# A change to a kernel

A Trainium2 kernel in Tile. Each change is traced through the code before it is run; then its result is given, and at the end why.

## The inputs

From the reference program:

~~~python
D_MODEL = 1024
BATCH = 1
SEQ = 1024
DEPTH = 1
DEC_BATCH = 8
DEC_SEQ = 1
PAST_LEN = 8192
PAGE_SIZE = 128
SSM_WIDTH = D_MODEL // 2
SSM_GROUP = 16
SSM_GROUPS = SSM_WIDTH // SSM_GROUP
SSM_STATE = 64
SGU_WIDTH = D_MODEL // 2
SGU_CHUNK = 128
SGU_HEADS = 4
SGU_HEAD_DIM = SGU_WIDTH // SGU_HEADS
D_FF = 4 * D_MODEL
PLE_DIM = 256
IN_COLS = SSM_WIDTH + 2 * SGU_WIDTH + 2 * D_MODEL
DN_ALPHA = float((2 * DEPTH) ** 0.25)
DN_BETA = float((8 * DEPTH) ** -0.25)
LN_EPS = 1e-5
kernel_name = "s5_gmlp_gated_hybrid_step"
_first_inputs = setup_inputs
_narrow_inputs = setup_inputs
~~~

The reference program's inputs, by name, type and shape:

~~~text
x_prompt: float32 [1, 1024, 1024]
x_sample: float32 [8, 1, 1024]
state_ssm_re: float32 [1, 8, 32, 64]
state_ssm_im: float32 [1, 8, 32, 64]
p_prompt: float32 [1, 1, 1024, 256]
p_sample: float32 [1, 8, 1, 256]
w_in: float32 [1, 1024, 3584]
b_in: float32 [1, 3584]
ssm_lambda_re: float32 [1, 32, 64]
ssm_lambda_im: float32 [1, 32, 64]
ssm_log_dt: float32 [1, 32]
ssm_b_re: float32 [1, 32, 64, 16]
ssm_b_im: float32 [1, 32, 64, 16]
ssm_c_re: float32 [1, 32, 16, 64]
ssm_c_im: float32 [1, 32, 16, 64]
ssm_d: float32 [1, 512]
w_glu: float32 [1, 512, 512]
b_glu: float32 [1, 512]
sgu_ln_g: float32 [1, 512]
sgu_ln_b: float32 [1, 512]
sgu_w: float32 [1, 4, 128, 128]
sgu_b: float32 [1, 4, 128]
w_branch_a: float32 [1, 512, 1024]
w_branch_b: float32 [1, 512, 1024]
w_out: float32 [1, 1024, 1024]
b_out: float32 [1, 1024]
ln1_g: float32 [1, 1024]
ln1_b: float32 [1, 1024]
w_up: float32 [1, 1024, 4096]
b_up: float32 [1, 4096]
w_down: float32 [1, 4096, 1024]
b_down: float32 [1, 1024]
w_ple: float32 [1, 256, 1024]
w_ple_gate: float32 [1, 1024, 1024]
b_ple_gate: float32 [1, 1024]
ln2_g: float32 [1, 1024]
ln2_b: float32 [1, 1024]
~~~

## The kernel

This version passes the check below. Parts that the changes do not touch are left out, as marked.

~~~python
from contextlib import ExitStack
import math
import numpy as np
import concourse.bass as bass
import concourse.tile as tile
from concourse import mybir
from concourse._compat import with_exitstack
F32 = mybir.dt.float32
F32R = mybir.dt.float32r
I32 = mybir.dt.int32
AF = mybir.ActivationFunctionType
ALU = mybir.AluOpType
PSUM = bass.MemoryType.PSUM
DRAM = bass.MemoryType.DRAM
D = 1024
SEQ = 1024
NS = 8
NTOK = SEQ + NS
NT = 3
TT = NTOK // NT
KD = D // 128
DFF = 4096
FB = DFF // 128
G = 32
ALPHA = float(2.0 ** 0.25)
# ... lines 26 to 31 stand in the diff
def _layout():
    n = 0
    for name, w in (
        ("b_ua", 4), ("b_ub", 4), ("b_v", 4), ("b_ga", 8), ("b_gb", 8), ("b_glu", 4), ("b_out", 8),
        ("ln1_g", 8), ("ln1_b", 8), ("b_up", FB), ("b_down", 8), ("b_pg", 8),
        ("ln2_g", 8), ("ln2_b", 8), ("lam_re", 16), ("lam_im", 16), ("log_dt", 16),
        ("ssm_d", 16), ("w00", 4), ("sb0", 4),
    ):
        _COLS[name] = (n, w)
        n += w
    return n
NVEC = _layout()
@with_exitstack
def hybrid_step_kernel(ctx: ExitStack, tc: tile.TileContext, i, o):
    nc = tc.nc
    V = nc.vector
    S = nc.scalar
# ... lines 49 to 60 stand in the diff
        return p.tile([128, NTOK] if shape is None else shape, dt, tag=tag, name=name or tag)
    def stt(eng, out, in0, sc, in1, op0, op1):
        eng.scalar_tensor_tensor(out=out, in0=in0, scalar=sc, in1=in1, op0=op0, op1=op1)
    def tt(eng, out, a, b, op):
        eng.tensor_tensor(out=out, in0=a, in1=b, op=op)
    def ts(eng, out, a, s1, s2, op0, op1):
        eng.tensor_scalar(out=out, in0=a, scalar1=s1, scalar2=s2, op0=op0, op1=op1)
    def ts1(eng, out, a, s1, op0):
        eng.tensor_scalar(out=out, in0=a, scalar1=s1, scalar2=None, op0=op0)
    vec = cpool.tile([128, NVEC], F32, tag="vec", name="vec")
    ident = cpool.tile([128, 128], F32, tag="ident", name="ident")
    ones = cpool.tile([128, 128], F32, tag="ones", name="ones")
    def col(name, j=0):
        n, _ = _COLS[name]
        return vec[:, n + j:n + j + 1]
    def cols(name):
        n, w = _COLS[name]
        return vec[:, n:n + w]
    def split(hi, lo, src, hi_eng="act"):
        if hi_eng == "act":
            S.activation(out=hi, in_=src, func=AF.Copy)
        else:
            V.tensor_copy(out=hi, in_=src)
        tt(V, lo, src, hi.bitcast(F32), ALU.subtract)
    def wsl(w, j):
        return (w[:, 0, j * 128:(j + 1) * 128], w[:, 1, j * 128:(j + 1) * 128])
    def mm3(out, ws, xs, t0, n, start=True, stop=True):
        last = len(ws) - 1
        for k in range(len(ws)):
            wh, wl = ws[k]
            xh, xl = xs[k]
            sl = slice(t0, t0 + n)
            T.matmul(out, wh, xh[:, sl], start=(start and k == 0), stop=False)
            T.matmul(out, wh, xl[:, sl], start=False, stop=False)
            T.matmul(out, wl, xh[:, sl], start=False, stop=(stop and k == last))
    def big():
        return psb.tile([128, 3, 512], F32, tag="big", name="big")
    def fv(ps):
        return ps[:, :, 0:TT]
    def f3(u):
        return u.rearrange("p (t n) -> p t n", t=NT)
    def mm_full(ws, xs, t0=0, n=NT):
        ps = big()
        last = len(ws) - 1
        for k in range(len(ws)):
            wh, wl = ws[k]
            ah, al = xs[k]
            for w_, x_, st_, sp_ in ((wh, ah, k == 0, False), (wh, al, False, False),
                                     (wl, ah, False, k == last)):
                for t in range(t0, t0 + n):
                    T.matmul(ps[:, t, 0:TT], w_, x_[:, t * TT:(t + 1) * TT], start=st_, stop=sp_)
        return ps
    class Stream:
        SPL, RAW = 3, 6
        def __init__(self):
            self.src, self.raw, self.tiles = [], {}, {}
            self.nd = self.ns = 0
        def dma(self, upto):
            while self.nd < len(self.src) and self.nd <= upto:
                raw = rawp.tile([128, 1024], F32, tag="raw", name="raw")
                nc.sync.dma_start(out=raw, in_=self.src[self.nd])
                self.raw[self.nd] = raw
                self.nd += 1
        def split(self, upto):
            while self.ns < len(self.src) and self.ns <= upto:
                self.dma(self.ns)
                w = hlp.tile([128, 2, 1024], F32R, tag="hl", name="hl")
                split(w[:, 0, :], w[:, 1, :], self.raw.pop(self.ns))
                self.tiles[self.ns] = w
                self.ns += 1
                self.dma(min(self.ns - 1 + 3, upto + 3))
        def get(self, idx):
            self.split(idx + self.SPL)
            return self.tiles.pop(idx)
    st = Stream()
    names = []
    def reg(name, ap):
        names.append(name)
        st.src.append(ap)
    for m in range(4):
        reg(("ua", m), i["w_ua"][m])
    for m in range(16):
        reg(("gate", m), i["w_gate"][m])
    for m in range(4):
        reg(("v", m), i["w_v"][m])
    for m in range(4):
        reg(("ub", m), i["w_ub"][m])
    for m in range(2):
        reg(("glu", m), i["w_glu"][m])
    for m in range(8):
        reg(("pab", m), i["w_pab"][m])
# ... lines 152 to 175 stand in the diff
    ud = [dram.tile([128, NTOK], F32, tag=f"ud{k}", name=f"ud{k}") for k in range(4)]
    yd = [dram.tile([128, NTOK], F32, tag=f"yd{k}", name=f"yd{k}") for k in range(4)]
    kp = [dram.tile([16, 8, 240], F32, tag=f"kp{k}", name=f"kp{k}") for k in range(4)]
    gd = [dram.tile([128, NTOK], F32, tag=f"gd{k}", name=f"gd{k}") for k in range(16)]
    xh = [unit(f"A{k}", F32R, name=f"xh{k}") for k in range(KD)]
    xl = [unit(f"A{8 + k}", F32R, name=f"xl{k}") for k in range(KD)]
    xs = list(zip(xh, xl))
    ssm_ctx = ExitStack()
    sp = ssm_ctx.enter_context(tc.tile_pool(name="ssm", bufs=1))
    sp2 = ssm_ctx.enter_context(tc.tile_pool(name="ssm2", bufs=2))
    xtags = ["O", "T", "M", "Y", "O", "T", "L", "Sst"]
    xn = [0]
    xraw = {}
    def dma_x(t, k0, n):
        tg = xtags[xn[0] % 8]
        raw = (sp2 if tg in "OT" else sp).tile([128, n, TT], F32, tag=tg, name="xraw")
        xn[0] += 1
        nc.sync.dma_start(out=raw, in_=i["xT"][k0:k0 + n, :, t * TT:(t + 1) * TT].rearrange("k p n -> p k n"))
        xraw[t, k0] = raw
    def split_x(t, k0, n):
        sl = slice(t * TT, (t + 1) * TT)
        for j in range(n):
            k = k0 + j
            split(xh[k][:, sl], xl[k][:, sl], xraw[t, k0][:, j, :], "act" if k % 2 else "dve")
    V.memset(ones, 1.0 / D)
    wps = pss.tile([128, 512], F32, tag="sm", name="wps")
    for _ in range(11):
        T.matmul(wps[:, 0:128], ones, ones, start=True, stop=True)
    w0 = rawp.tile([128, 1024], F32, tag="raw", name="raw")
    h0_ = hlp.tile([128, 2, 1024], F32R, tag="hl", name="hl")
    for k in range(2):
        c = slice(k * 512, (k + 1) * 512)
        dma_x(0, k, 1)
        nc.sync.dma_start(out=w0[:, c], in_=i["w_ua"][0][:, c])
    for k in range(2):
        c = slice(k * 512, (k + 1) * 512)
        V.tensor_copy(out=xh[k][:, 0:TT], in_=xraw[0, k][:, 0, :])
        S.activation(out=h0_[:, 0, c], in_=w0[:, c], func=AF.Copy)
        tt(V, xl[k][:, 0:TT], xraw[0, k][:, 0, :], xh[k][:, 0:TT].bitcast(F32), ALU.subtract)
        tt(V, h0_[:, 1, c], w0[:, c], h0_[:, 0, c].bitcast(F32), ALU.subtract)
    st.tiles[0] = h0_
# ... lines 217 to 232 left out
    def uw_sl(m, k):
        c0 = (k % 2) * 512 + m * 128
# ... lines 235 to 239 left out
    cur = [None, 3]
# ... lines 241 to 246 left out
        S.activation(out=ubuf[m][:, t * TT:(t + 1) * TT], in_=r, func=AF.Identity, bias=col("b_ua", m))
    def ua_kouter(t):
        sl = slice(t * TT, (t + 1) * TT)
        rr = [region(t, m) for m in range(4)]
        for k in range(KD):
            for m in range(4):
                wh, wl = uw_sl(m, k)
# ... lines 254 to 264 left out
    for m in range(4):
        r_ = region(1, m)
        mm3(r_, [uw_sl(m, k) for k in range(KD)], xs, TT, TT)
# ... lines 268 to 278 left out
    def sm(shape=(128, 16), dt=F32, tag=None):
        cnt[0] += 1
        return sp.tile(list(shape), dt, tag=tag or f"s{cnt[0]}", name=f"s{cnt[0]}")
# ... lines 282 to 302 left out
        V.tensor_copy(out=ki, in_=k)
# ... lines 304 to 357 left out
    V.reciprocal(out=den, in_=den)
# ... lines 359 to 398 left out
    V.tensor_copy(out=er[:, 1, :], in_=pwr[:, 8, :])
    V.tensor_copy(out=ei[:, 1, :], in_=pwi[:, 8, :])
# ... lines 401 to 408 left out
    def setup_dve(q):
# ... lines 410 to 412 left out
        for g2 in range(2):
            pr = slice(64 * g2, 64 * g2 + 64)
# ... lines 415 to 447 left out
        for ri, src in enumerate((car, nai)):
# ... lines 449 to 453 left out
        ps = pss.tile([128, 512], F32, tag="sm", name="kps")
# ... lines 455 to 460 left out
        S.activation(out=kz[:, :, 1:8, :], in_=psv[:, :, 1:8, :], func=AF.Copy)
# ... lines 462 to 468 left out
        Tt = sp2.tile([128, 8, 128], F32, tag="T", name="Tt")
# ... lines 470 to 476 left out
            ps = pss.tile([128, 512], F32, tag="sm", name="tps")
# ... lines 478 to 481 left out
    def load_u(q):
        U = sp2.tile([128, 8, UC], F32, tag="U", name="U")
        Uq[q] = U
        src = ud[q].rearrange("(g c) x -> c g x", g=8)
# ... lines 486 to 497 left out
    def ssm_S(q):
# ... lines 499 to 501 left out
        done = 0
        for n in (3, 3, 2):
            ps = pss.tile([128, 512], F32, tag="sm", name="sps")
# ... lines 505 to 539 left out
        V.tensor_copy(out=cr_[:, 0, :], in_=er[:, 8, :])
        V.tensor_copy(out=cr_[:, 1, :], in_=ei[:, 8, :])
# ... lines 542 to 552 left out
        V.tensor_copy(out=C[:, :, :, 1:17], in_=Lv[:, :, :, :, 7])
# ... lines 554 to 558 left out
        V.tensor_copy(out=outst[:, :, g8], in_=C[:, :, :, 16])
# ... lines 560 to 591 left out
    def ssm_y(q):
        Hst = stS[q // 2]
        Y = sp.tile([128, 8, HC], F32, tag="Y", name="Y")
        done = 0
        for n in (3, 3, 2):
            ps = pss.tile([128, 512], F32, tag="sm", name="yps")
# ... lines 598 to 605 left out
        dst = yd[q].rearrange("(g c) x -> c g x", g=8)
# ... lines 607 to 612 left out
    for mp in range(2):
# ... lines 614 to 622 left out
    def gate_tile(m, t):
        if t == 0:
            gps[m] = (W("gate", m), big())
        w, ps = gps[m]
        mm3(ps[:, t, 0:TT], [wsl(w, k) for k in range(KD)], xs, t * TT, TT)
        if t == NT - 1:
            sg = unit(f"T{m % 2}", name="sg")
            S.activation(out=f3(sg), in_=fv(ps), func=AF.Sigmoid,
                         bias=col("b_ga" if m < 8 else "b_gb", m % 8))
# ... lines 632 to 668 left out
    for slot in range(48):
# ... lines 670 to 674 left out
    pools["B"] = ctx.enter_context(tc.tile_pool(name="unitsB", bufs=1))
# ... lines 676 to 685 left out
    RS_K = -0.375 * C1 ** 5
    def rsqrt_(y, x, a, b):
        yi = y.bitcast(I32)
        V.tensor_scalar(out=yi, in0=x.bitcast(I32), scalar1=1, scalar2=None,
                        op0=ALU.logical_shift_right)
        ts(V, yi, yi, -1.0, 1595932665.0, ALU.mult, ALU.add)
        tt(V, a, y, y, ALU.mult)
        tt(V, b, a, x, ALU.mult)
        stt(V, y, b, -2.38924456, y, ALU.add, ALU.mult)
        tt(V, a, y, y, ALU.mult)
        tt(V, b, a, x, ALU.mult)
        stt(V, a, b, -RS_A, b, ALU.add, ALU.mult)
        stt(V, y, a, RS_B, y, ALU.add, ALU.mult)
# ... lines 699 to 708 left out
    def y_in(m):
        r_ = unit(f"T{m % 2}", name="yr")
        nc.sync.dma_start(out=r_, in_=yd[m])
        S.activation(out=yt[m][:, 0:SEQ].rearrange("p (n s j) -> p s n j", s=8, n=8),
                     in_=r_[:, 0:SEQ].rearrange("p (s n j) -> p s n j", s=8, n=8),
                     func=AF.Gelu_apprx_tanh)
        S.activation(out=yt[m][:, SEQ:NTOK], in_=r_[:, SEQ:NTOK], func=AF.Gelu_apprx_tanh)
# ... lines 716 to 718 left out
        ps = mm_full([wsl(w, k) for k in range(KD)], xs)
        u = unit(f"B{m}", name=f"vf{m}")
        S.activation(out=f3(u), in_=fv(ps), func=AF.Gelu_apprx_tanh, bias=col("b_v", m))
# ... lines 722 to 729 left out
        ps = pss.tile([128, 512], F32, tag="sm", name="vps")
# ... lines 731 to 733 left out
        S.activation(out=v, in_=ps[0:np_, :], func=AF.Copy)
        V.bn_stats(out=vst[0:np_, n, :], in_=v)
        V.bn_aggr(out=vmv[0:np_, n, :], in_=vst[0:np_, n, :])
# ... lines 737 to 755 left out
        ps = big()
# ... lines 757 to 773 left out
        ps = big()
# ... lines 775 to 793 left out
        S.activation(out=f3(ubt[m]), in_=fv(ps), func=AF.Gelu_apprx_tanh, bias=col("b_ub", m))
# ... lines 795 to 807 left out
    for m in range(4):
        if m % 2 == 0:
            w = W("glu", m // 2)
        ps = mm_full([wsl(w, 4 * (m % 2) + k) for k in range(4)], yhl)
        sg = unit(f"T{m % 2}", name="sg")
        S.activation(out=f3(sg), in_=fv(ps), func=AF.Sigmoid, bias=col("b_glu", m))
# ... lines 814 to 821 left out
    mg = []
# ... lines 823 to 843 left out
    def ln_steps(src, t0, n, total, tmpu, gname, bname, fin):
        sl = slice(t0, t0 + n)
        y = total[:, sl]
        a, b, x = (tmpu[:, k * TT:k * TT + n] for k in range(3))
        pm = pss.tile([128, 512], F32, tag="sm", name="mps")
        mean = pm[:, 0:n]
        T.matmul(mean, ones, total[:, sl], start=True, stop=True)
        for m in range(8):
            tt(V, src[m][:, sl], src[m][:, sl], mean, ALU.subtract)
            part, eng = ((y, P), (x, V))[m % 2]
            if m < 2:
                S.activation(out=part, in_=src[m][:, sl], func=AF.Square)
            else:
                sq = (a, b)[m % 2]
                S.activation(out=sq, in_=src[m][:, sl], func=AF.Square)
                tt(eng, part, part, sq, ALU.add)
            if m % 4 == 3:
                yield
        yield
        pv = pss.tile([128, 512], F32, tag="sm", name="vps")
        var = pv[:, 0:n]
        T.matmul(var, ones, y, start=True, stop=False)
        T.matmul(var, ones, x, start=False, stop=True)
        yield
        ts1(V, x, var, EPS, ALU.add)
        rsqrt_(y, x, a, b)
        yield
        for m in range(8):
            s_ = src[m][:, sl]
            stt(V, s_, s_, col(gname, m), y, ALU.mult, ALU.mult)
            S.activation(out=s_, in_=s_, func=AF.Identity, scale=RS_K, bias=col(bname, m))
            if fin is not None:
                fin(m, sl)
            if m % 4 == 3:
                yield
    def ln_last(src, t0, n, total, tmpu, gname, bname, fin, step_):
        sl = slice(t0, t0 + n)
        xs_ = [s_[:, sl] for s_ in src]
        a, b, x = (tmpu[:, k * TT:k * TT + n] for k in range(3))
        d2, dl = (tmpv[:, k * TT:k * TT + n] for k in range(2))
        y, ssq = total[:, sl], tmpv[:, 2 * TT:2 * TT + n]
        q4, q5, q6 = (tmpw[:, k * TT:k * TT + n] for k in range(3))
        if step_ < 7:
            if step_ == 4:
                pm = pss.tile([128, 512], F32, tag="sm", name="mps")
                T.matmul(pm[:, 0:n], ones5, y, start=True, stop=True)
                V.tensor_copy(out=dl, in_=pm[:, 0:n])
            for m in (range(5) if step_ == 4 else (step_,)):
                tt(V, xs_[m], xs_[m], dl, ALU.subtract)
                sq = (ssq, a, b, a, q4, q5, q6)[m]
                S.activation(out=sq, in_=xs_[m], func=AF.Square)
                if 0 < m < 4:
                    tt(P, ssq, ssq, sq, ALU.add)
                elif m > 4:
                    tt(V, q4, q4, sq, ALU.add)
            return
        pm = pss.tile([128, 512], F32, tag="sm", name="mps")
        pv = pss.tile([128, 512], F32, tag="sm", name="vps")
        tt(V, xs_[7], xs_[7], dl, ALU.subtract)
        S.activation(out=b, in_=xs_[7], func=AF.Square)
        for m in (5, 6):
            T.matmul(pm[:, 0:n], ones, xs_[m], start=(m == 5), stop=False)
        for k, sq in enumerate((ssq, q4)):
            T.matmul(pv[:, 0:n], ones, sq, start=(k == 0), stop=False)
        T.matmul(pm[:, 0:n], ones, xs_[7], start=False, stop=True)
        T.matmul(pv[:, 0:n], ones, b, start=False, stop=True)
        S.activation(out=d2, in_=pm[:, 0:n], func=AF.Square)
        S.activation(out=dl, in_=pm[:, 0:n], func=AF.Copy)
        stt(V, x, pv[:, 0:n], EPS, d2, ALU.add, ALU.subtract)
        for m in range(8):
            tt(P, xs_[m], xs_[m], dl, ALU.subtract)
        rsqrt_(y, x, a, b)
        for m in range(8):
            stt(V, xs_[m], xs_[m], col(gname, m), y, ALU.mult, ALU.mult)
            if m in (7,):
                ts(V, xs_[m], xs_[m], RS_K, col(bname, m), ALU.mult, ALU.add)
            else:
                S.activation(out=xs_[m], in_=xs_[m], func=AF.Identity, scale=RS_K, bias=col(bname, m))
            fin(m, sl)
    class Queue:
        def __init__(self):
            self.q = []
        def add(self, gen):
            self.q.append(gen)
        def pull(self, n=1):
            while n and self.q:
                try:
                    next(self.q[0])
                    n -= 1
                except StopIteration:
                    self.q.pop(0)
# ... lines 935 to 1109 stand in the diff
    def kslices(w, nm):
        k, n = w.shape
        return np.ascontiguousarray(
            w.reshape(k // 128, 128, n // 128, 128).transpose(2, 1, 0, 3)).reshape(n // 128, 128, k)
    def colv(v):
        return v.reshape(-1, 128).T
    d = {}
    def order(x):
        return x.reshape(8, 16, CH, -1).transpose(0, 2, 1, 3).reshape(SEQ, -1)
    xp = order(A["x_prompt"][0])
    X = np.concatenate([xp, A["x_sample"][:, 0, :]], axis=0)
    d["xT"] = np.ascontiguousarray(X.T).reshape(KD, 128, NTOK)
    pp = order(A["p_prompt"][0, 0])
    PP = np.concatenate([pp, A["p_sample"][0, :, 0, :]], axis=0)
    d["pT"] = np.ascontiguousarray(PP.T).reshape(2, 128, NTOK)
    w_in = A["w_in"][0]
    d["w_ua"] = w_in[:, 0:512].reshape(4, 2, 128, 512).transpose(0, 2, 1, 3).reshape(4, 128, 1024)
    d["w_ub"] = kslices(w_in[:, 512:1024], 4)
    d["w_v"] = kslices(w_in[:, 1024:1536], 4)
    d["w_gate"] = kslices(w_in[:, 1536:3584], 16)
    d["w_glu"] = kslices(A["w_glu"][0], 4).reshape(2, 2, 128, 512).transpose(0, 2, 1, 3).reshape(2, 128, 1024)
# ... lines 1131 to 1142 stand in the diff
    vec = np.zeros((128, NVEC), f)
    def put(name, v, rows=128):
        n, w = _COLS[name]
        vec[:rows, n:n + w] = v
    put("b_ua", colv(b_in[0:512]))
    put("b_ub", colv(b_in[512:1024]))
    put("b_v", colv(b_in[1024:1536]))
    put("b_ga", colv(b_in[1536:2560]))
    put("b_gb", colv(b_in[2560:3584]))
    put("b_glu", colv(A["b_glu"][0]))
    for n in ("b_out", "ln1_g", "ln1_b", "b_up", "b_down", "ln2_g", "ln2_b"):
        put(n, colv(A[n][0]))
    put("b_pg", colv(A["b_ple_gate"][0]))
    put("lam_re", sep(A["ssm_lambda_re"][0]))
    put("lam_im", sep(A["ssm_lambda_im"][0]))
    put("log_dt", sep(np.repeat(A["ssm_log_dt"][0][:, None], 64, axis=1)))
    put("ssm_d", A["ssm_d"][0].reshape(16, 2, 16).transpose(1, 2, 0).reshape(32, 16), 32)
    put("w00", A["sgu_w"][0][:, 0, 0][None, :])
    put("sb0", A["sgu_b"][0][:, 0][None, :])
    d["vec"] = vec
    def sepb(x):
        return x.reshape(16, 2, 64, 16).transpose(1, 2, 0, 3).reshape(128, 16, 16)
# ... lines 1165 to 1167 left out
    def seph(x):
        return x.reshape(NS, 16, 2, 64).transpose(2, 3, 1, 0).reshape(128, 16, NS)
# ... lines 1170 to 1172 left out
    perm = np.arange(128).reshape(16, 8).T.reshape(128)
    sb = A["sgu_b"][0][:, perm].reshape(512)
    bc = np.concatenate([A["sgu_ln_g"][0], A["sgu_ln_b"][0], sb])
    d["bcv"] = np.repeat(bc[None, :], 128, axis=0)
    wt = A["sgu_w"][0][:, perm][:, :, perm].transpose(2, 0, 1).reshape(128, 512)
    mask = np.tril(np.ones((128, 128), f))[perm][:, perm].T
    d["sgu_w"] = np.concatenate([wt, mask], axis=1)
    return {k: np.ascontiguousarray(v, dtype=f) for k, v in d.items()}
_OUTS = {"o_y": (KD, 128, NTOK), "o_state": (128, 2, 16), "o_sstate": (128, 2, 16, NS), "o_v": (NS, 512)}
# ... lines 1182 to 1201 left out
~~~

## The check

Each version is built for the chip and then run in the instruction-level simulator with its race detector on. The run must end, and the outputs must be finite and agree with the reference within bounds. A version can fail by a data race, a semaphore race, a deadlock, NaN or inf, wrong values, a read of memory that it has not written, or a refusal by the build. The simulator fills memory that was never written with NaN and refuses most reads of bytes that still belong to an earlier tile. Tile gives a tile its slot at its first write; tiles of one tag take their slots in the order in which the code first writes them, while other ready work may be reordered; a deadlock over slots is found when the kernel is built. The race detector takes semaphore waits and drains, with what follows from them, as order. Queue order serves between TensorE's matmuls and transposes, except in the row-tile case below; on another engine it does not order a compute instruction's write after an earlier compute instruction's read, whatever the distance. It also counts as data races, when nothing orders them, two engines on one PSUM bank and 32-partition quadrant, reads included; two matmuls from different row tiles of one tiling mode into one bank and quadrant; and two Pool instructions in which different Q7 cores both read or both write the same 16 partitions, the cores being counted from each operand's start partition. A wait on an engine's compute instruction covers its earlier compute instructions. Most reads of SBUF or PSUM bytes last written under another tensor's name are refused, padding included.

## Change 1, to the kernel above

~~~diff
--- before.py
+++ after.py
@@ -26,6 +26,8 @@
 EPS = 1e-5
 CH = 8
 NCH = SEQ // CH
+HF = NTOK // 2
+QT = HF // 2
 UC = NCH + 2 * NS
 HC = NCH + NS
 _COLS = {}
@@ -49,12 +51,13 @@
     P = nc.gpsimd
     T = nc.tensor
     cpool = ctx.enter_context(tc.tile_pool(name="const", bufs=1))
-    rawp = ctx.enter_context(tc.tile_pool(name="raw", bufs=3))
+    rawp = ctx.enter_context(tc.tile_pool(name="raw", bufs=4))
     hlp = ctx.enter_context(tc.tile_pool(name="hl", bufs=4))
     dram = ctx.enter_context(tc.tile_pool(name="dram", bufs=1, space=DRAM))
     ua_pool = ctx.enter_context(tc.tile_pool(name="unitsA", bufs=1))
     pss = ctx.enter_context(tc.tile_pool(name="pss", bufs=2, space=PSUM))
-    psb = ctx.enter_context(tc.tile_pool(name="psb", bufs=2, space=PSUM))
+    psb_ctx = ExitStack()
+    psb = psb_ctx.enter_context(tc.tile_pool(name="psb", bufs=2, space=PSUM))
     pools = {"A": ua_pool}
     def unit(tag, dt=F32, shape=None, name=None):
         p = pools["B"] if tag[0] == "B" else pools["A"]
@@ -152,24 +155,13 @@
     for p_ in range(2):
         for m in range(8):
             reg(("out", p_, m), i["w_out"][m])
-    for m in range(2):
-        reg(("ple", m), i["w_ple"][m])
-    for p_ in range(2):
-        for m in range(8):
-            reg(("pg", p_, m), i["w_pg"][m])
-    NG = FB // 4
-    for f in range(4):
-        reg(("up", f), i["w_up"][f])
-    for g in range(NG - 2):
-        reg(("up", 4 * g + 4), i["w_up"][4 * g + 4])
-        for mp in range(4):
-            reg(("down", g, mp), i["w_down"][g * 4 + mp])
-        for j in range(1, 4):
-            reg(("up", 4 * g + 4 + j), i["w_up"][4 * g + 4 + j])
-    for f in range(28, 32):
-        reg(("up", f), i["w_up"][f])
-    for m in range(4):
-        reg(("dl", m), i["w_dl"][m])
+    for m in range(8):
+        reg(("pg", 0, m), i["w_pg"][m])
+    PGO = (0, 4, 1, 5, 2, 6, 3, 7)
+    for j, m in enumerate(PGO):
+        if j % 4 == 0:
+            reg(("ple", j // 4), i["w_ple"][j // 4])
+        reg(("pg", 1, m), i["w_pg"][m])
     order = {n: k for k, n in enumerate(names)}
     def W(*name):
         return st.get(order[name])
@@ -935,175 +927,457 @@
         def drain(self):
             self.pull(1 << 30)
     lnq = Queue()
+    psb_ctx.close()
+    psq = ctx.enter_context(tc.tile_pool(name="psq", bufs=3, space=PSUM))
+    def region2():
+        return psq.tile([128, 2, 512], F32, tag="q", name="q")
+    def rv(ps):
+        return ps[:, :, 0:QT]
+    def h2(u):
+        return u.rearrange("p (j n) -> p j n", j=2)
+    def mm_half(ps, ws, xs_, start=True, stop=True):
+        last = len(ws) - 1
+        for k in range(len(ws)):
+            wh, wl = ws[k]
+            ah, al = xs_[k]
+            for w_, x_, st_, sp_ in ((wh, ah, start and k == 0, False), (wh, al, False, False),
+                                     (wl, ah, False, stop and k == last)):
+                for j in range(2):
+                    T.matmul(ps[:, j, 0:QT], w_, x_[:, j * QT:(j + 1) * QT], start=st_, stop=sp_,
+                             skip_group_check=True)
     pre = [unit(f"A{m}", name=f"pre{m}") for m in range(8)]
     ssum = unit("T0", name="ssum")
     tmpu = unit("T1", name="lnt")
     xtag = ["B12", "B17", "B18", "B19"]
     xrs = {}
     passes = [(p_, m) for p_ in range(2) for m in range(8)]
-    tiles = {0: (0, 1), 1: (1, 2)}
-    def mm_pass(ws, xs_, t0, n):
-        if n > 1:
-            return mm_full(ws, xs_, t0, n)[:, t0:t0 + n, 0:TT]
-        r_ = big()[:, 0, 0:TT]
-        mm3(r_, ws, xs_, t0 * TT, TT)
-        return r_.unsqueeze(1)
+    half = lambda p_: slice(p_ * HF, (p_ + 1) * HF)
+    quarter = lambda j: slice(j * QT, (j + 1) * QT)
     def load_xr(j):
         if j < len(passes):
             p_, m = passes[j]
-            t0, n = tiles[p_]
             xr = unit(xtag[j % 4], name="xr")
-            nc.sync.dma_start(out=xr[:, 0:n * TT], in_=i["xT"][m][:, t0 * TT:(t0 + n) * TT])
+            nc.sync.dma_start(out=xr[:, 0:HF], in_=i["xT"][m][:, half(p_)])
             xrs[j] = xr
+    b1tags = {(0, m): t_ for m, t_ in enumerate(
+        ["A12", "A13", "A14", "A15", "B8", "B9", "B10", "B11"])}
+    b1tags.update({(1, m): t_ for m, t_ in enumerate(
+        ["A8", "A9", "A10", "A11", "B0", "B1", "B2", "B3"])})
+    xb = {}
+    def x1_split(m, sl):
+        p_ = sl.start // HF
+        if (p_, m) not in xb:
+            xb[p_, m] = unit(b1tags[p_, m], F32R, [128, 2, HF], name=f"xb{p_}_{m}")
+        o_ = slice(sl.start - p_ * HF, sl.stop - p_ * HF)
+        u = xb[p_, m]
+        split(u[:, 0, o_], u[:, 1, o_], pre[m][:, sl], "act" if m % 2 else "dve")
+    def xops(tiles):
+        return [(u[:, 0, :], u[:, 1, :]) for u in tiles]
     load_xr(0)
     load_xr(1)
     for j, (p_, m) in enumerate(passes):
         w = W("out", p_, m)
         load_xr(j + 2)
-        t0, n = tiles[p_]
-        sl = slice(t0 * TT, (t0 + n) * TT)
-        xr = xrs.pop(j)[:, 0:n * TT]
+        sl = half(p_)
+        xr = xrs.pop(j)[:, 0:HF]
         S.activation(out=xr, in_=xr, func=AF.Identity, scale=ALPHA, bias=col("b_out", m))
-        ps = mm_pass([wsl(w, k) for k in range(KD)], mg, t0, n)
-        v3 = lambda u: u.rearrange("p (t n) -> p t n", n=TT)
-        tt(V, v3(pre[m][:, sl]), ps, v3(xr), ALU.add)
+        ps = region2()
+        mm_half(ps, [wsl(w, k) for k in range(KD)], [(a[:, sl], b[:, sl]) for a, b in mg])
+        tt(V, h2(pre[m][:, sl]), rv(ps), h2(xr), ALU.add)
         if m == 1:
             tt(P, ssum[:, sl], pre[0][:, sl], pre[1][:, sl], ALU.add)
         elif m > 1:
             tt(P if m < 7 else V, ssum[:, sl], ssum[:, sl], pre[m][:, sl], ALU.add)
         if p_ == 0 and m == 7:
-            lnq.add(ln_steps(pre, 0, TT, ssum, tmpu, "ln1_g", "ln1_b", None))
-            cur[1] = 3
+            for q in range(2):
+                lnq.add(ln_steps(pre, q * QT, QT, ssum, tmpu, "ln1_g", "ln1_b", x1_split))
         if p_ == 1:
-            lnq.pull(1)
+            lnq.pull(2)
+    lnq.drain()
+    for q in range(2, 4):
+        lnq.add(ln_steps(pre, q * QT, QT, ssum, tmpu, "ln1_g", "ln1_b", x1_split))
+    acctags = ["B4", "B5", "B6", "B7", "B13", "B14", "B15", "B16"]
     ph = []
     for k in range(2):
-        praw = unit(f"B{8 + k}", name=f"praw{k}")
+        praw = unit(acctags[6 + k], name=f"praw{k}")
         nc.sync.dma_start(out=praw, in_=i["pT"][k])
-        a, b = unit(f"A{12 + k}", F32R, name=f"ph{k}"), unit(f"A{14 + k}", F32R, name=f"pl{k}")
+        a, b = unit(xtag[2 * k], F32R, name=f"ph{k}"), unit(xtag[2 * k + 1], F32R, name=f"pl{k}")
         split(a, b, praw)
         ph.append((a, b))
-    x1tags = ["B0", "B1", "B2", "B3", "B4", "B5", "B6", "B7", "A8", "A9", "A10", "A11",
-              "B13", "B14", "B15", "B16"]
-    x1hl = [(unit(x1tags[2 * m], F32R, name=f"x1h{m}"), unit(x1tags[2 * m + 1], F32R, name=f"x1l{m}"))
-            for m in range(8)]
-    acctags = ["B10", "B11", "B8", "B9", "B12", "B17", "B18", "B19"]
     acc = [unit(acctags[m], name=f"acc{m}") for m in range(8)]
+    accd = [dram.tile([128, NTOK], F32, tag=f"accd{m}", name=f"accd{m}") for m in range(8)]
+    def pg(p_, m):
+        w = W("pg", p_, m)
+        ps = region2()
+        mm_half(ps, [wsl(w, k) for k in range(KD)], xops([xb[p_, k] for k in range(KD)]))
+        S.activation(out=h2(acc[m][:, half(p_)]), in_=rv(ps), func=AF.Sigmoid, bias=col("b_pg", m))
+    for m in range(8):
+        pg(0, m)
+        lnq.pull(3)
     lnq.drain()
-    def x1_split(m, sl):
-        split(x1hl[m][0][:, sl], x1hl[m][1][:, sl], pre[m][:, sl], "act" if m % 2 else "dve")
+    ttags = [["T0", "T1", "B4", "B13"], ["A0", "A4", "B5", "B14"], ["A1", "A5", "B6", "B15"],
+             ["A2", "A6", "B7", "B16"]]
+    acctags = ["B4", "B5", "B6", "B7", "B13", "B14", "B15", "B16"]
+    xq = {n: [None] * 4 for n in ("11", "21", "22", "T1", "T2", "T3", "T4")}
+    for k in range(4):
+        xq["11"][k], xq["21"][k], xq["22"][k] = xb[0, k], xb[0, k + 4], xb[1, k + 4]
+    def x1_comb(k):
+        b11, b12 = pre[k][:, half(0)], pre[k][:, half(1)]
+        b21, b22 = pre[k + 4][:, half(0)], pre[k + 4][:, half(1)]
+        tt(V, b11, b12, b11, ALU.subtract)
+        tt(V, b12, b22, b12, ALU.subtract)
+        tt(V, b22, b22, b11, ALU.subtract)
+        tt(V, b21, b21, b22, ALU.subtract)
+        for n, src, tg in zip(("T1", "T2", "T3", "T4"), (b11, b22, b12, b21), ttags[k]):
+            u = unit(tg, F32R, [128, 2, HF], name=f"x{n}_{k}")
+            split(u[:, 0, :], u[:, 1, :], src, "act" if n in ("T1", "T3") else "dve")
+            xq[n][k] = u
+    for j, m in enumerate(PGO):
+        if j % 4 == 0:
+            wp = W("ple", j // 4)
+        pg(1, m)
+        for p_ in range(2):
+            ps = region2()
+            mm_half(ps, [wsl(wp, 2 * (j % 4) + k) for k in range(2)],
+                    [(a[:, half(p_)], b[:, half(p_)]) for a, b in ph])
+            tt(V, h2(acc[m][:, half(p_)]), h2(acc[m][:, half(p_)]), rv(ps), ALU.mult)
+        stt(V, acc[m], pre[m], ALPHA, acc[m], ALU.mult, ALU.add)
+        nc.sync.dma_start(out=accd[m], in_=acc[m])
+        if j % 2:
+            x1_comb(m - 4)
+    PROD = {"P1": "11", "P2": "21", "P3": "22", "P4": "T4", "P5": "T1", "P6": "T2", "P7": "T3"}
+    hd = [dram.tile([7, 2, 128, HF], F32, tag=f"hd{k}", name=f"hd{k}") for k in range(8)]
+    HD = {"11": 0, "21": 1, "22": 2, "T1": 3, "T3": 4, "T2": 5, "T4": 6}
+    C5 = slice(0, 512)
+    D5 = slice(512, 1024)
+    UPO = [("P1", 0, C5), ("P5", 0, D5), ("P6", 1, C5), ("P3", 1, D5), ("P7", 2, C5), ("P2", 2, D5),
+           ("P4", 3, D5)]
+    NP = FB // 2
+    wq = {}
+    done = [0]
+    def raw_():
+        return rawp.tile([128, 1024], F32, tag="raw", name="raw")
+    def hl_():
+        return hlp.tile([128, 2, 1024], F32R, tag="hl", name="hl")
+    upr = {}
+    def up_prep(n):
+        p, t = n // 4, n % 4
+        if t == 0:
+            ra, rb, rc, rd = (raw_() for _ in range(4))
+            upr[p] = (ra, rb, rc, rd)
+            nc.sync.dma_start(out=ra[:, C5], in_=i["w_up"][p][:, C5])
+            nc.sync.dma_start(out=rd, in_=i["w_up"][p + NP])
+            nc.sync.dma_start(out=rc[:, D5], in_=i["w_up"][p][:, D5])
+        ra, rb, rc, rd = upr[p]
+        if t == 0:
+            tt(V, ra[:, D5], rd[:, C5], rd[:, D5], ALU.add)
+        elif t == 1:
+            tt(V, rb[:, C5], ra[:, D5], ra[:, C5], ALU.subtract)
+            tt(V, rb[:, D5], rc[:, D5], rb[:, C5], ALU.subtract)
+        elif t == 2:
+            tt(V, rc[:, C5], ra[:, C5], rd[:, C5], ALU.subtract)
+        w = hl_()
+        c = D5 if t == 3 else slice(0, 1024)
+        split(w[:, 0, c], w[:, 1, c], (ra, rb, rc, rd)[t][:, c])
+        wq[n] = w
+    def up_ahead(n):
+        while done[0] < 4 * NP and done[0] <= n:
+            up_prep(done[0])
+            done[0] += 1
+    free = ["A3", "A7"] + [b1tags[1, k] for k in range(4)] + xtag
+    ptags, htags = free[0:2], (free[2:6], free[6:10])
+    def up_pair(p):
+        tg = htags[p % 2]
+        hA, hB, tA, tB = (unit(tg[k], F32, [128, 2, HF], name=nm)
+                          for k, nm in enumerate(("hA", "hB", "tA", "tB")))
+        pu = unit(ptags[0], F32, [128, 2, HF], name="pu")
+        p5 = unit(ptags[1], F32, [128, 2, HF], name="p5")[:, 0]
+        p1s, u2s = pu[:, 0], pu[:, 1]
+        b1, b2 = col("b_up", p), col("b_up", p + NP)
+        a, c, b = region2(), region2(), region2()
+        ps = {"P1": a, "P6": a, "P7": a, "P4": a, "P5": c, "P3": c, "P2": b}
+        for nm, t, cs_ in UPO:
+            up_ahead(4 * p + t + 3)
+            w = wq[4 * p + t]
+            c0 = cs_.start
+            mm_half(ps[nm], [(w[:, 0, c0 + 128 * k:c0 + 128 * k + 128],
+                              w[:, 1, c0 + 128 * k:c0 + 128 * k + 128]) for k in range(4)],
+                    xops(xq[PROD[nm]]), start=nm in ("P1", "P5", "P2"))
+            r_ = rv(ps[nm])
+            if nm == "P1":
+                S.activation(out=h2(p1s), in_=r_, func=AF.Copy)
+            elif nm == "P5":
+                S.activation(out=h2(p5), in_=r_, func=AF.Copy)
+            elif nm == "P6":
+                S.activation(out=h2(u2s), in_=r_, func=AF.Copy)
+            elif nm == "P3":
+                stt(V, h2(hA[:, 1]), r_, b1, h2(u2s), ALU.add, ALU.add)
+            elif nm == "P7":
+                stt(V, h2(hB[:, 1]), r_, b2, h2(p5), ALU.add, ALU.add)
+            elif nm == "P2":
+                stt(V, h2(hA[:, 0]), r_, b1, h2(p1s), ALU.add, ALU.add)
+                stt(V, hA, hA, 0.0, hA, ALU.max, ALU.mult)
+            else:
+                S.activation(out=h2(hB[:, 0]), in_=r_, func=AF.Identity, bias=b2)
+                stt(V, hB, hB, 0.0, hB, ALU.max, ALU.mult)
+        for k in range(4):
+            wq.pop(4 * p + k)
+        d_ = hd[p // 2]
+        put = lambda q, n, src: nc.gpsimd.dma_start(
+            out=d_[q:q + n, p % 2].rearrange("q p n -> p q n"), in_=src)
+        tt(P, tA[:, 0], hA[:, 1], hA[:, 0], ALU.subtract)
+        put(0, 1, hA[:, 0:1])
+        tt(P, tA[:, 1], hB[:, 1], hA[:, 1], ALU.subtract)
+        tt(P, tB[:, 0], hB[:, 1], tA[:, 0], ALU.subtract)
+        put(3, 2, tA)
+        tt(P, tB[:, 1], hB[:, 0], tB[:, 0], ALU.subtract)
+        put(1, 2, hB)
+        put(5, 2, tB)
+    for p in range(NP):
+        up_pair(p)
+    DNO = ["P1", "P2", "P6", "P7", "P4", "P5", "P3"]
+    s1d = [dram.tile([128, 1024], F32, tag=f"s1d{k}", name=f"s1d{k}") for k in range(8)]
+    s2d = [dram.tile([128, 1024], F32, tag=f"s2d{k}", name=f"s2d{k}") for k in range(8)]
+    pools_free = [f"A{k}" for k in range(16)] + ["T0", "T1"] + [f"B{k}" for k in range(20)]
+    acc2tags = ["A3", "A7"] + [b1tags[1, k] for k in range(4)] + ["B12", "B17"]
+    rest = [t_ for t_ in pools_free if t_ not in acc2tags]
+    utags, rtags, xrtags, ntags = rest[0:2], rest[2:5], rest[5:8], rest[8:]
+    NH = len(ntags)
+    acc = []
     for m in range(8):
-        x1_split(m, slice(0, TT))
-    for t in (1, 2):
-        lnq.add(ln_steps(pre, t * TT, TT, ssum, tmpu, "ln1_g", "ln1_b", x1_split))
-    for m in range(8):
-        if m % 4 == 0:
-            w = W("ple", m // 4)
-        ps = mm_full([wsl(w, 2 * (m % 4) + k) for k in range(2)], ph)
-        S.activation(out=f3(acc[m]), in_=fv(ps), func=AF.Copy)
-        lnq.pull(1)
-    for j, (p_, m) in enumerate(passes):
-        w = W("pg", p_, m)
-        t0, n = tiles[p_]
-        if p_ == 1 and m == 0:
-            lnq.drain()
-        ps = mm_pass([wsl(w, k) for k in range(KD)], x1hl, t0, n)
-        sl = slice(t0 * TT, (t0 + n) * TT)
-        sg = unit("A12" if m % 2 else "A13", name="sg")
-        S.activation(out=f3(sg)[:, t0:t0 + n, :], in_=ps, func=AF.Sigmoid, bias=col("b_pg", m))
-        tt(V, acc[m][:, sl], acc[m][:, sl], sg[:, sl], ALU.mult)
-        S.activation(out=pre[m][:, sl], in_=pre[m][:, sl], func=AF.Identity, scale=ALPHA,
-                     bias=col("b_down", m))
-        tt(V, acc[m][:, sl], acc[m][:, sl], pre[m][:, sl], ALU.add)
-        if p_ == 0:
-            lnq.pull(1)
-    htags = [(f"A{2 * j}", f"A{2 * j + 1}") for j in range(4)] + [("A12", "A13"), ("A14", "A15")]
-    hs = {}
-    def up(f, defer=False):
-        w = W("up", f)
-        ps = mm_full([wsl(w, k) for k in range(KD)], x1hl)
-        r_ = unit("T0" if f % 2 else "T1", name="relu")
-        S.activation(out=f3(r_), in_=fv(ps), func=AF.Relu, bias=col("b_up", f))
-        tt(V, r_, r_, r_, ALU.mult)
-        if defer:
+        u = unit(acc2tags[m], name=f"acb{m}")
+        nc.sync.dma_start(out=u, in_=accd[m])
+        acc.append(u)
+    us = [unit(utags[k], F32, [128, 2, HF], name=f"us{k}") for k in range(2)]
+    usl = [us[m // 2][:, m % 2] for m in range(4)]
+    wn = [0]
+    wdn = {}
+    xrn = [0]
+    def xraw_():
+        xrn[0] += 1
+        return unit(xrtags[xrn[0] % 3], F32, [128, 1024], name="rawx")
+    def dn_src(m, j, kh):
+        return i["w_dn"][m][:, j * 2048 + kh * 1024:j * 2048 + kh * 1024 + 1024]
+    def dn_raw(pr, mp, kh, own=False):
+        def ld(src, extra=False):
+            r_ = xraw_() if extra and not own else raw_()
+            nc.sync.dma_start(out=r_, in_=src)
             return r_
-        up_split(f, r_, htags[f % 6])
-    def up_split(f, r_, tags):
-        a, b = unit(tags[0], F32R, name="hh"), unit(tags[1], F32R, name="hl_")
-        split(a, b, r_)
-        hs[f] = (a, b)
-    def down(g):
-        for m in range(8):
-            if m % 2 == 0:
-                w = W("down", g, m // 2)
-            ps = mm_full([wsl(w, 4 * (m % 2) + k) for k in range(4)], [hs[4 * g + k] for k in range(4)])
-            tt(V, f3(acc[m]), f3(acc[m]), fv(ps), ALU.add)
-    for f in range(4):
-        up(f)
-    for g in range(NG - 2):
-        up(4 * g + 4)
-        down(g)
-        for j in range(1, 4):
-            up(4 * g + 4 + j)
-    up(28)
-    up(29)
-    late = [(f, up(f, True)) for f in (30, 31)]
-    for (f, r_), tags in zip(late, (("B0", "B1"), ("B2", "B3"))):
-        up_split(f, r_, tags)
-    sum2 = unit("B13", name="sum2")
-    tmp2 = unit("B14", name="lnt2")
-    tmpv = unit("B15", name="lnt3")
-    tmpw = unit("T0", name="lnt4")
-    ones5 = unit("B16", shape=[128, 128], name="ones5")
-    V.memset(ones5, 1.0 / 640.0)
-    sum_ = lambda m, sl, eng: tt(eng, sum2[:, sl], acc[0][:, sl] if m == 1 else sum2[:, sl],
-                                 acc[m][:, sl], ALU.add)
-    wd = {}
-    for m in range(4):
-        w = W("dl", m)
-        wd[m] = (w[:, 0, :], w[:, 1, :])
-    for m, tags in zip(range(4, 8), (("B4", "B5"), ("B6", "B7"), ("A8", "A9"), ("A10", "A11"))):
-        raw = rawp.tile([128, 1024], F32, tag="raw", name="rawd")
-        nc.sync.dma_start(out=raw, in_=i["w_dl"][m])
-        a, b = unit(tags[0], F32R, name="dh"), unit(tags[1], F32R, name="dl")
-        split(a[:, 0:1024], b[:, 0:1024], raw)
-        wd[m] = (a, b)
-    hk = [hs[24 + k] for k in range(8)]
-    LT = NTOK // 4
-    def dmm(r_, m, t0, ks):
-        for k in ks:
-            c = slice(k * 128, (k + 1) * 128)
-            wh, wl = wd[m][0][:, c], wd[m][1][:, c]
-            xh_, xl_ = hk[k][0][:, t0:t0 + LT], hk[k][1][:, t0:t0 + LT]
-            T.matmul(r_, wh, xh_, start=(k == 0), stop=False)
-            T.matmul(r_, wh, xl_, start=False, stop=False)
-            T.matmul(r_, wl, xh_, start=False, stop=(k == 7))
+        if pr == "P1":
+            return ld(dn_src(mp, 0, kh))
+        if pr == "P2":
+            return ld(dn_src(mp, 1, kh))
+        if pr == "P4":
+            return ld(dn_src(mp + 4, 1, kh))
+        if pr == "P5":
+            return ld(s1d[2 * mp + kh])
+        if pr == "P6":
+            r1 = ld(dn_src(mp + 4, 0, kh), True)
+            r2 = ld(dn_src(mp + 4, 1, kh))
+            r3 = ld(dn_src(mp, 0, kh), True)
+            tt(V, r1, r1, r2, ALU.add)
+            nc.sync.dma_start(out=s1d[2 * mp + kh], in_=r1)
+            tt(V, r2, r1, r3, ALU.subtract)
+            nc.sync.dma_start(out=s2d[2 * mp + kh], in_=r2)
+            return r2
+        if pr == "P7":
+            r1 = ld(dn_src(mp, 0, kh))
+            r2 = ld(dn_src(mp + 4, 0, kh), True)
+        else:
+            r1 = ld(dn_src(mp, 1, kh))
+            r2 = ld(s2d[2 * mp + kh], True)
+        tt(V, r1, r1, r2, ALU.subtract)
+        return r1
+    seq = [(pr, mp, kh) for pr in DNO for mp in range(4) for kh in range(2)]
+    def dn_ahead(n, last=len(seq)):
+        while wn[0] < last and wn[0] <= n:
+            r_ = dn_raw(*seq[wn[0]])
+            w = hl_()
+            split(w[:, 0, :], w[:, 1, :], r_)
+            wdn[wn[0]] = (w[:, 0, :], w[:, 1, :])
+            wn[0] += 1
+    hn = [0]
+    hraw = {}
+    hop = {}
+    def h_load(n):
+        if n >= 56 or n in hraw:
+            return
+        r_ = unit(rtags[n % 3], F32, [128, 2, HF], name="hraw")
+        nc.sync.dma_start(out=r_, in_=hd[n % 8][HD[PROD[DNO[n // 8]]]].rearrange("s p n -> p s n"))
+        hraw[n] = r_
+    def h_prep(n):
+        if n >= 112:
+            return
+        h_load(n // 2)
+        u = unit(ntags[n % NH], F32R, [128, 2, HF], name="hop")
+        src = hraw[n // 2][:, n % 2]
+        if n % 4 == 3:
+            V.tensor_copy(out=u[:, 0, :], in_=src)
+        else:
+            S.activation(out=u[:, 0, :], in_=src, func=AF.Copy)
+        tt(P if n % 3 == 2 else V, u[:, 1, :], src, u[:, 0, :].bitcast(F32), ALU.subtract)
+        hop[n] = (u[:, 0, :], u[:, 1, :])
+        if n % 2:
+            hraw.pop(n // 2)
+            h_load(n // 2 + 1)
+            h_load(n // 2 + 2)
+    def h_ahead(n):
+        while hn[0] <= min(n, 111):
+            h_prep(hn[0])
+            hn[0] += 1
     def ln2_out(m, sl):
         (nc.scalar if m in (5, 7) else nc.sync).dma_start(out=o["o_y"][m][:, sl], in_=acc[m][:, sl])
-    for t in range(4):
-        t0 = t * LT
-        sl = slice(t0, t0 + LT)
-        rg = {}
-        if t == 0:
-            for m in range(4):
-                rg[m] = (big()[:, 0, 0:LT] if m < 2 else
-                         pss.tile([128, 512], F32, tag="sm", name="one")[:, 0:LT])
-                dmm(rg[m], m, t0, range(6))
+    def kmm(r_, w, x_, st_, sp_):
+        wh, wl = w
+        xh_, xl_ = x_
+        T.matmul(r_, wh, xh_, start=st_, stop=False, skip_group_check=True)
+        T.matmul(r_, wh, xl_, start=False, stop=False, skip_group_check=True)
+        T.matmul(r_, wl, xh_, start=False, stop=sp_, skip_group_check=True)
+    def dn_unit(pi, mp):
+        pr = DNO[pi]
+        ps = region2()
+        for k in range(16):
+            n = (pi * 4 + mp) * 2 + k // 8
+            if k % 8 == 0:
+                dn_ahead(n + 3, 48)
+            w = wdn[n]
+            c = slice((k % 8) * 128, (k % 8) * 128 + 128)
+            wk = (w[0][:, c], w[1][:, c])
+            xk = hop[16 * pi + k]
+            for w_, x_, st_, sp_ in ((wk[0], xk[0], k == 0, False), (wk[0], xk[1], False, False),
+                                     (wk[1], xk[0], False, k == 15)):
+                for j in range(2):
+                    T.matmul(ps[:, j, 0:QT], w_, x_[:, quarter(j)], start=st_, stop=sp_,
+                             skip_group_check=True)
+            if mp == 3:
+                hop.pop(16 * pi + k)
+                h_ahead(16 * pi + k + NH)
+            if k % 8 == 7:
+                wdn.pop(n)
+        r_ = rv(ps)
+        A1, A2 = acc[mp], acc[mp + 4]
+        q1, q2 = half(0), half(1)
+        b1, b2 = col("b_down", mp), col("b_down", mp + 4)
+        u = usl[mp]
+        add = lambda dst: tt(V, h2(dst), h2(dst), r_, ALU.add)
+        if pr == "P1":
+            S.activation(out=h2(u), in_=r_, func=AF.Copy)
+            stt(V, h2(A1[:, q1]), r_, b1, h2(A1[:, q1]), ALU.add, ALU.add)
+        elif pr == "P2":
+            add(A1[:, q1])
+        elif pr == "P6":
+            add(u)
+            stt(V, A1[:, q2], u, b1, A1[:, q2], ALU.add, ALU.add)
+        elif pr == "P7":
+            add(u)
+            stt(V, A2[:, q1], u, b2, A2[:, q1], ALU.add, ALU.add)
+            stt(V, A2[:, q2], u, b2, A2[:, q2], ALU.add, ALU.add)
+        elif pr == "P4":
+            add(A2[:, q1])
+        elif pr == "P5":
+            add(A2[:, q2])
+            add(A1[:, q2])
+    h_ahead(NH - 1)
+    def sum_(ms, sl, first):
+        for k, m in enumerate(ms):
+            if first and k == 0:
+                continue
+            tt(P, sum2[:, sl], acc[ms[0]][:, sl] if first and k == 1 else sum2[:, sl],
+               acc[m][:, sl], ALU.add)
+    perm = [4, 5, 6, 7, 0, 1, 2, 3]
+    accp = [acc[m] for m in perm]
+    def ln_last(t0, n, step_):
+        sl = slice(t0, t0 + n)
+        xs_ = [s_[:, sl] for s_ in accp]
+        a, b, x = (tmp2[:, k * TT:k * TT + n] for k in range(3))
+        d2, dl = (tmpv[:, k * TT:k * TT + n] for k in range(2))
+        y, ssq = sum2[:, sl], tmpv[:, 2 * TT:2 * TT + n]
+        q4, q5, q6 = (tmpw[:, k * TT:k * TT + n] for k in range(3))
+        if step_ < 7:
+            if step_ == 4:
+                pm = pss.tile([128, 512], F32, tag="sm", name="mps")
+                T.matmul(pm[:, 0:n], ones5, y, start=True, stop=True)
+                V.tensor_copy(out=dl, in_=pm[:, 0:n])
+            for m in (range(5) if step_ == 4 else (step_,)):
+                tt(V, xs_[m], xs_[m], dl, ALU.subtract)
+                sq = (ssq, a, b, a, q4, q5, q6)[m]
+                S.activation(out=sq, in_=xs_[m], func=AF.Square)
+                if 0 < m < 4:
+                    tt(P, ssq, ssq, sq, ALU.add)
+                elif m > 4:
+                    tt(V, q4, q4, sq, ALU.add)
+            return
+        pm = pss.tile([128, 512], F32, tag="sm", name="mps")
+        pv = pss.tile([128, 512], F32, tag="sm", name="vps")
+        tt(V, xs_[7], xs_[7], dl, ALU.subtract)
+        S.activation(out=b, in_=xs_[7], func=AF.Square)
+        for m in (5, 6):
+            T.matmul(pm[:, 0:n], ones, xs_[m], start=(m == 5), stop=False)
+        for k, sq in enumerate((ssq, q4)):
+            T.matmul(pv[:, 0:n], ones, sq, start=(k == 0), stop=False)
+        T.matmul(pm[:, 0:n], ones, xs_[7], start=False, stop=True)
+        T.matmul(pv[:, 0:n], ones, b, start=False, stop=True)
+        S.activation(out=d2, in_=pm[:, 0:n], func=AF.Square)
+        S.activation(out=dl, in_=pm[:, 0:n], func=AF.Copy)
+        stt(V, x, pv[:, 0:n], EPS, d2, ALU.add, ALU.subtract)
         for m in range(8):
-            if m in rg:
-                dmm(rg[m], m, t0, (6, 7))
+            tt(P, xs_[m], xs_[m], dl, ALU.subtract)
+        rsqrt_(y, x, a, b)
+        for m in range(8):
+            stt(V, xs_[m], xs_[m], col("ln2_g", perm[m]), y, ALU.mult, ALU.mult)
+            if m in (7,):
+                ts(V, xs_[m], xs_[m], RS_K, col("ln2_b", perm[m]), ALU.mult, ALU.add)
             else:
-                rg[m] = big()[:, 0, 0:LT]
-                dmm(rg[m], m, t0, range(8))
-            tt(V, acc[m][:, sl], acc[m][:, sl], rg[m], ALU.add)
-            if 0 < m < (8 if t < 3 else 5):
-                sum_(m, sl, P if m < (7 if t < 3 else 4) else V)
-            lnq.pull(1)
-            if t == 3 and m >= 4:
-                ln_last(acc, t0, LT, sum2, tmp2, "ln2_g", "ln2_b", ln2_out, m)
-        lnq.drain()
-        if t < 3:
-            lnq.add(ln_steps(acc, t0, LT, sum2, tmp2, "ln2_g", "ln2_b", ln2_out))
+                S.activation(out=xs_[m], in_=xs_[m], func=AF.Identity, scale=RS_K,
+                             bias=col("ln2_b", perm[m]))
+            ln2_out(perm[m], sl)
+    for pi in range(5):
+        for mp in range(4):
+            dn_unit(pi, mp)
+    sum2 = unit(utags[0], name="sum2")
+    tmp2 = unit(utags[1], name="lnt2")
+    for q in range(2):
+        sum_(list(range(8)), quarter(q), True)
+        lnq.add(ln_steps(acc, q * QT, QT, sum2, tmp2, "ln2_g", "ln2_b", ln2_out))
+    for mp in range(4):
+        dn_unit(5, mp)
+        lnq.pull(5)
+    lnq.drain()
+    otags = [ntags[n % NH] for n in range(112, 96 + NH)] + xrtags[0:2]
+    assert len(otags) == 8
+    tmpv = unit(rtags[0], name="lnt3")
+    tmpw = unit(rtags[1], name="lnt4")
+    ones5 = unit(xrtags[2], shape=[128, 128], name="ones5")
+    V.memset(ones5, 1.0 / 640.0)
+    dn_ahead(51)
+    for n in range(52, 56):
+        r_ = dn_raw(*seq[n], own=True)
+        a, b = (unit(otags[2 * (n - 52) + k], F32R, [128, 1024], name="dh") for k in range(2))
+        split(a, b, r_)
+        wdn[n] = (a, b)
+    for q in range(2, 4):
+        sl = quarter(q)
+        sum_([4, 5, 6, 7], sl, True)
+        for mp in range(4):
+            r_ = region2()[:, 0, 0:QT]
+            for k in range(16):
+                w = wdn[48 + 2 * mp + k // 8]
+                c = slice((k % 8) * 128, (k % 8) * 128 + 128)
+                x_ = hop[96 + k]
+                kmm(r_, (w[0][:, c], w[1][:, c]),
+                    (x_[0][:, quarter(q - 2)], x_[1][:, quarter(q - 2)]), k == 0, k == 15)
+            tt(V, acc[mp][:, sl], acc[mp][:, sl], r_, ALU.add)
+            if q == 2:
+                sum_([mp], sl, False)
+                if mp == 3:
+                    lnq.add(ln_steps(acc, q * QT, QT, sum2, tmp2, "ln2_g", "ln2_b", ln2_out))
+            else:
+                lnq.pull(5)
+                if mp == 3:
+                    lnq.drain()
+                if mp == 0:
+                    tt(V, sum2[:, sl], sum2[:, sl], acc[0][:, sl], ALU.add)
+                ln_last(q * QT, QT, 4 + mp)
 def _prepare(a):
     f = np.float32
     A = {k: np.asarray(v) for k, v in a.items()}
@@ -1131,12 +1405,11 @@
     pa, pb = kslices(A["w_branch_a"][0], 8), kslices(A["w_branch_b"][0], 8)
     d["w_pab"] = np.concatenate([pa, pb], axis=2)
     d["w_out"] = kslices(A["w_out"][0], 8)
-    d["w_ple"] = kslices(A["w_ple"][0], 8).reshape(2, 4, 128, 256).transpose(0, 2, 1, 3).reshape(2, 128, 1024)
+    d["w_ple"] = kslices(A["w_ple"][0], 8)[[0, 4, 1, 5, 2, 6, 3, 7]].reshape(
+        2, 4, 128, 256).transpose(0, 2, 1, 3).reshape(2, 128, 1024)
     d["w_pg"] = kslices(A["w_ple_gate"][0], 8)
     d["w_up"] = kslices(A["w_up"][0], FB)
-    wd = A["w_down"][0].reshape(8, 4, 128, 4, 2, 128)
-    d["w_down"] = wd[:6].transpose(0, 3, 2, 4, 1, 5).reshape(24, 128, 1024)
-    d["w_dl"] = kslices(A["w_down"][0][3072:], 8)
+    d["w_dn"] = kslices(A["w_down"][0], 8)
     b_in = A["b_in"][0]
     def sep(x):
         return x.reshape(16, 2, 64).transpose(1, 2, 0).reshape(128, 16)
~~~

### Trace

1. The diff in order:
- New constants `HF`=516 and `QT`=258.
- `rawp` goes to 4 slots; `psb` moves into its own `ExitStack`.
- Stream registration is cut to pg/ple, with `ple` between the second-half `pg` entries.
- `psb` closes and `psq` opens: 3 slots of two banks.
- Out passes run by halves; `x1_split` fills `xb` through `b1tags`.
- pg/ple write `acc`, spilled to `accd`. `x1_comb` forms T1..T4 over tags of dead tiles.
- `up_pair` is a seven-product scheme whose results go to DRAM `hd`.
- `dn_unit` runs six of the seven products with raws in tag "raw" and in `xrtags`, operands in `ntags`, and scratch `s1d`/`s2d`.
- The tail sets up `tmpv`, `tmpw`, `ones5`, `dn_ahead(51)`, then the last product and `ln_last`.
- `_prepare` reorders `w_ple` and adds `w_dn`.

2. PSUM: `pss` has 2 slots of one bank and `psq` 3 of `[128, 2, 512]` F32, so 2 + 6 = 8 banks, the number the Trainium skill's PSUM page gives. Each `j` is a whole 2 KiB bank and 258 columns fit it, so a `start` clears only its own accumulation. Closed.

3. SBUF: raw 16384, hl 32768, eighteen A/T units of 4128 (74304), twenty B units (82560), and vec, ident and ones 768 + 512 + 512 = 1792: 207808 bytes. About 212992 are usable. Whether further `cpool` tiles stand in the left-out lines cannot be read, so the total cannot be completed; nothing printed exceeds the limit.

4. Does holding `wp` starve tag "hl"? Let `ple` be stream index i. `get(i+1)` splits up to i+4 while i..i+3 hold all four slots. The slot of i+1 frees after `pg(1,0)`, and i+4 is first needed at `pg(1,5)`, so three rotating slots suffice with one held. The order `ple0, pg 0,4,1,5, ple1, pg 2,6,3,7` equals the `W` call order. Closed.

5. Algebra of up. Raws hold A11 (`ra[:, C5]`), S1=A21+A22, S2=S1-A11, S4=A12-S2, S3=A11-A21, A12 and A22. `x1_comb` gives T1=B12-B11, T3=B22-B12, T2=B22-T1, T4=B21-T2. Accumulator `a` goes P1, +P6, +P7, +P4 = C21. `c`=P5+P3 plus U2 gives C12. P7 plus p5 gives C22. `b`=P2 plus P1 gives C11. Signs agree, since T4 is the negated usual one and P4 is added. `stt(V, hA, hA, 0.0, hA, ALU.max, ALU.mult)` is relu squared.

6. Are raw bytes read before they are written in `up_prep`? At t=2, `rc[:, C5]` is computed and `rc[:, D5]` was loaded at t=0. At t=3 only `D5` is split, and P4 reads only `D5`. First writes run ra, rd, rc, rb, and all four are finished before the next pair's t=0. Closed.

7. Tags in `x1_comb`. k=0 uses T0, T1 (`ssum`, `tmpu`, drained) and B4, B13 (`acc[0]`, `acc[4]`, already sent to `accd`). k=1 uses A0, A4, the sources of k=0, and B5, B14. k=3 uses A2, A6, B7, B16. Free afterwards are A3, A7, A8..A11 and `xtag`, exactly `free`. The tags of `mg` stand in left-out lines, so their overlap with `b1tags` is not judged.

8. Down operands. `hd` indices 0..6 match `put`: 0 = hA first half, 1..2 = hB, 3..4 = T1, T3, 5..6 = T2, T4. `rest` has 30 tags: `utags` A0, A1; `rtags` A2, A4, A5; `xrtags` A6, A12, A13; `ntags` 22. Hop n+22 reuses the tag of n only after n is popped at `mp == 3`: n=0 to 22, n=50 to 72, n=89 to 111. Hops 96..111 take ntags 8..21, 0, 1, and `otags` takes 2..7 plus A6 and A12. Closed for `otags`.

9. Who owns A13 at the tail? `ones5 = unit(xrtags[2], shape=[128, 128], name="ones5")` and `V.memset(ones5, 1.0 / 640.0)` come before `dn_ahead(51)`. Are there later users of `xrtags[2]`? `xraw_` does `xrn[0] += 1` and takes `xrtags[xrn[0] % 3]`. Calls so far:
- P6: eight entries with two `extra` loads each, 16.
- P7: eight entries with one, 8, total 24.
- P1, P2, P4, P5: none.

The loop calls are capped by `dn_ahead(n + 3, 48)`, so none of P3's entries 48..55 ran earlier.

10. `dn_ahead(51)` runs n=48..51, all P3, each with `r2 = ld(s2d[2 * mp + kh], True)` and `own` False, so `xraw_` is used. Call 25 (n=48): 25 % 3 = 1, A12. Call 26 (n=49): 26 % 3 = 2, A13. Call 27 (n=50): A6. Call 28 (n=51): A12. The raw tile of n=49 therefore takes the tag that `ones5` holds; `unitsA` has `bufs=1`.

11. When is `ones5` released? Its only reads are `T.matmul(pm[:, 0:n], ones5, y, ...)` in the new `ln_last` at `step_ == 4`, called in q=3 at mp=0. Could it run before n=49 is loaded? `y` is `sum2[:, sl]`, last updated by `tt(V, sum2[:, sl], sum2[:, sl], acc[0][:, sl], ALU.add)`. That `acc[0]` quarter comes from `tt(V, acc[mp]..., r_, ALU.add)` for q=3, mp=0, whose matmuls k=8..15 read `wdn[48 + 2 * 0 + 1]`, that is `wdn[49]`. `wdn[49]` is the split of `r1 - r2`, where `r2` is the tile waiting for A13.

12. The cycle: load of n=49's `r2` into A13 → subtraction → split `wdn[49]` → q=3, mp=0 matmuls → `acc[0]` → `sum2` → ones5 matmul → release of `ones5` → that load. Could reordering break it by writing `r2` into A13 before the memset? First writes of one tag keep code order, and the memset comes first. The edges are data dependences, not queue order, so reordering other work does not help.

13. Remaining places: entries 52..55 use `own=True`, hence tag "raw", and do not touch A13. `tmpv` and `tmpw` on A2 and A4 follow the last `hraw` use, since hop 111 is prepared at pi=5, k=9. The new `ln_last` permutes g and b columns consistently through `perm`.

14. Weighing: the SBUF total stays open, but no printed line overruns it. The A13 cycle follows from printed lines on every schedule, and a deadlock over slots is found when the kernel is built. The forecast is a deadlock between `ones5` and the P3 raw tile of n=49.

Verdict before the run: it deadlocks (chance of passing: 3 in 100).

### Result

The version deadlocked.

~~~text
DeadlockException: Deadlock detected!
Tile rawx_13828 (needed by I-13829, InstDMACopy from kernel.py::1164) is waiting for a slot of tag 'A13' of pool 'unitsA' (bufs=1); all of that tag's slots are held by ones5_13816.
Tile raw_13852 (needed by I-13853, InstDMACopy from kernel.py::1164) is waiting for a slot of tag 'raw' (without tag= or offset=, a tile's tag is its name) of pool 'raw' (bufs=4); all of that tag's slots are held by raw_13826, raw_13834, raw_13842, raw_13850.
If the tiles on a line above must be live at the same time, raise bufs= for their tag or give some of them another tag.
  line 1471, in kernel: with tile.TileContext(nc) as tc:
~~~

## Trying a fix

Steps 9 to 12 found this fault. The message's `rawx_13828` is the P3 tile of n=49, call 26, and `ones5_13816` holds the single A13 slot. The second line, `raw_13852` behind four held raw tiles, is the queue behind it. `ones5` must be first written after the last `xraw_` call.

~~~diff
--- before.py
+++ after.py
@@ -1348,7 +1348,7 @@
     tmpv = unit(rtags[0], name="lnt3")
     tmpw = unit(rtags[1], name="lnt4")
+    dn_ahead(51)
     ones5 = unit(xrtags[2], shape=[128, 128], name="ones5")
     V.memset(ones5, 1.0 / 640.0)
-    dn_ahead(51)
     for n in range(52, 56):
         r_ = dn_raw(*seq[n], own=True)
~~~

Entry 49 now uses A13 before `ones5`, whose memset waits only for that entry's subtraction. Entries 52 to 55 take two raw tiles each from four slots, and `otags` omits A13, so no later tile needs the slot. No space is added. The printed tail shows no other cycle, and its sums and bank use hold. What remains is a race or a value error that the failed build could not show. Chance of passing: 82 in 100.

The patched version passed the check.

The pass confirms that moving the two `ones5` lines below `dn_ahead(51)` cures the deadlock, and that the check finds no second fault; the patched version was not run on a chip. "`ones5` must be first written after the last `xraw_` call" is too strong: n=50 and 51 take A6 and A12, and a tag outside that cycle would also serve. It gives up only the early memset. `rtags[2]` is such a tag: its last tile is `hraw` of index 53, and no tile of the printed tail takes it.

## Why change 1 failed

The deciding rule comes from the check's text: tiles of one tag are first written in code order. With `bufs=1`, an early holder whose last reader depends on a later tile of its tag can never be released. Before the change, `ones5` took B16 after its `x1tags` user, and the `w_dl` loads went to tag "raw", so no later printed load shared its slot.

On a chip. The build stops while the instructions are being ordered, so no program exists and nothing reaches a chip.

The trace in hindsight. The forecast of the trace was right, and by the true cause. Step 9's count of 24 calls decided it, and steps 10 to 12 hold. Step 13 left out that tag "raw" also stalls, which the message's second line adds. Steps 3 and 7 kept their doubts about left-out lines open. The patched version, with only the `ones5` lines moved, settles that the SBUF total fits and that the `mg` tags raise no failure in this check.

To carry over. When a constant tile borrows a tag from a rotating scratch list in a one-slot pool, count the calls to see which later load lands on that tag, and check whether the constant's last reader depends on that load.
